# A change to a kernel

A Trainium2 kernel in raw Bass. Each change is traced through the code before it is run; then its result is given, and at the end why.

## The inputs

From the reference program:

~~~python
D_MODEL = 1024
BATCH = 1
SEQ = 128
DEPTH = 2
DEC_BATCH = 1
DEC_SEQ = 1024
PAST_LEN = 128
GRID_W = 64
MLA_HEADS = 6
MLA_Q_RANK = 384
MLA_KV_RANK = 256
MLA_NOPE_DIM = 64
MLA_ROPE_DIM = 32
MLA_V_DIM = 64
MLA_QK_DIM = MLA_NOPE_DIM + MLA_ROPE_DIM
MLA_WIDTH = MLA_HEADS * MLA_V_DIM
FNET_GROUPS = 4
FNET_GROUP_DIM = 64
FNET_WIDTH = FNET_GROUPS * FNET_GROUP_DIM
GQA_HEADS = 6
GQA_KV_HEADS = 2
GQA_HEAD_DIM = 64
GQA_GROUP = GQA_HEADS // GQA_KV_HEADS
GQA_WIDTH = GQA_HEADS * GQA_HEAD_DIM
MIX_WIDTH = MLA_WIDTH + FNET_WIDTH + GQA_WIDTH
IN_SIZES = (MLA_Q_RANK, MLA_KV_RANK, MLA_ROPE_DIM, FNET_WIDTH,
            GQA_WIDTH, GQA_KV_HEADS * GQA_HEAD_DIM, GQA_KV_HEADS * GQA_HEAD_DIM)
IN_WIDTH = sum(IN_SIZES)
D_FF = -(-8 * D_MODEL // (3 * 256)) * 256
ROPE_THETA = 10000.0
EPS = 1e-6
Q_BLOCK = 128
kernel_name = "hybrid_mla_fnet_gqa_diffusion_step"
~~~

The reference program's inputs, by name, type and shape:

~~~text
x_prompt: float32 [1, 128, 1024]
x_sample: float32 [1, 1024, 1024]
cache_mla_ckv: float32 [1, 2, 128, 256]
cache_mla_krope: float32 [1, 2, 128, 32]
cache_gqa_k: float32 [1, 2, 128, 2, 64]
cache_gqa_v: float32 [1, 2, 128, 2, 64]
c: float32 [1, 1024]
c_ctx: float32 [1024]
w_ada: float32 [2, 1024, 6144]
b_ada: float32 [2, 6144]
g_norm1: float32 [2, 1024]
g_norm2: float32 [2, 1024]
w_in: float32 [2, 1024, 1568]
g_q_a: float32 [2, 384]
w_q_up: float32 [2, 384, 576]
g_kv_a: float32 [2, 256]
w_kv_up: float32 [2, 256, 768]
g_q_head: float32 [2, 64]
g_k_head: float32 [2, 64]
w_out: float32 [2, 1024, 1024]
w_ffn_gate: float32 [2, 1024, 2816]
w_ffn_up: float32 [2, 1024, 2816]
w_ffn_down: float32 [2, 2816, 1024]
g_final: float32 [1024]
~~~

## The kernel

This version passes the check below. Parts that the changes do not touch are left out, as marked.

~~~python
from contextlib import ExitStack
import numpy as np
import concourse.bass as bass
from concourse import mybir
F32 = mybir.dt.float32
F32R = mybir.dt.float32r
ALU = mybir.AluOpType
ACT = mybir.ActivationFunctionType
AX_X = mybir.AxisListType.X
P = 128
D_MODEL, DEPTH, EPS = 1024, 2, 1e-6
CTX, LAT, PAST = 128, 1024, 128
T = CTX + LAT
KEYS = CTX + PAST + LAT
KT = KEYS // P
DK = D_MODEL // P
G, GW = 3, T // 3
NOPE, ROPE, VD, HEADS = 64, 32, 64, 6
QR, KVR = 384, 256
D_FF = 2816
CHUNKS = D_FF // (2 * P)
MLA_SCALE = (NOPE + ROPE) ** -0.5
GQA_SCALE = VD ** -0.5
# ... lines 24 to 26 left out
IN_TILES = [("u", 672, 128), ("u", 800, 128), ("cq", 0, 128), ("cq", 128, 128), ("cq", 256, 128),
            ("ckv", 384, 128), ("ckv", 512, 128), ("kr", 640, 32), ("gk", 1312, 128), ("gv", 1440, 128),
            ("gq", 928, 128), ("gq", 1056, 128), ("gq", 1184, 128)]
N_IN, N_DFT, N_QUP, N_KVUP, N_OUT, N_FFN = len(IN_TILES), 2 * (LAT // P), 3, 2, DK, 6 * CHUNKS
U_DFT = N_IN
U_QUP = U_DFT + N_DFT
U_KVUP = U_QUP + N_QUP
U_OUT = U_KVUP + N_KVUP
U_FFN = U_OUT + N_OUT
UNITS = U_FFN + N_FFN
RING, STAGES = 6, 3
def loads_through(u):
    return sum(2 if U_QUP <= v < U_OUT else 1 for v in range(u % STAGES, u + 1, STAGES))
STAGE_LOADS = [loads_through(UNITS - STAGES + s) for s in range(STAGES)]
assert UNITS % RING == 0 and U_FFN % RING == 0 and RING % STAGES == 0
ROW = {"u": 0, "cq": 256, "ckv": 640, "gk": 896, "gq": 1024}
# ... lines 43 to 47 left out
E_K = E_V + KT
KGW, KG = KEYS // 4, 4
EVJ = E_K + 3 * KG
EV_SLOTS = 6
# ... lines 52 to 54 left out
R_DFT = 15
# ... lines 56 to 65 left out
assert len(R_USES) % RO_SLOTS == 0
# ... lines 67 to 70 left out
    total, after = [0] * slots, []
# ... lines 72 to 75 left out
EV_AFTER, EV_TOTAL = store_counts([ev_stores(e) for e in range(EVJ)], EV_SLOTS)
RO_AFTER, RO_TOTAL = store_counts([k for _, _, k in R_USES], RO_SLOTS)
def r_loads(kind, t):
    return {"cq": 1, "ckv": 1, "gk": 6, "gq": 6}.get(kind) or (10 if t == 0 else 8)
RL_AFTER, RL_TOTAL = store_counts([r_loads(k, t) for k, t, _ in R_JOBS], 2)
# ... lines 81 to 86 stand in the diff
    return s % 9 == 8
def chunk_no(s, c=0):
    return 25 * (s // 9) + 3 * (s % 9) + c
# ... lines 90 to 96 left out
def build(nc, a, o):
    ctx = ExitStack()
    with ctx:
# ... lines 100 to 113 left out
        w_hi = keep("w_hi", [P, RING, 1024], F32R)
        w_lo = keep("w_lo", [P, RING, 1024], F32R)
        w_in_st = keep("w_stage", [P, STAGES, 1024])
        wk = keep("wk", [P, 4, GW])
        kst = place("kst", [P, KEYS], F32, at[0] - 4 * GW * 4)
# ... lines 119 to 137 left out
        neg_max = keep("neg_max", [P, TILES])
        exp_sum = keep("exp_sum", [P, TILES])
        exp_inv = keep("exp_inv", [P, TILES])
        ph = at[0]
        def phase(first, *tensors):
            got, off = [], ph + first
# ... lines 144 to 146 left out
            assert off <= room, (tensors[-1][0], off - room)
# ... lines 148 to 161 left out
        qst, vst, mq_hi, mq_lo, mk_hi, mk_lo, mv, gq2, gk2, gk_lo, gv2, pt_hi, pt_lo, o_bot, o_sum = phase(
            0, ("qst", [P, T], F32), ("vst", [P, KT, VD], F32), ("mq_hi", [P, T], F32R), ("mq_lo", [P, T], F32R),
            ("mk_hi", [P, KEYS], F32R), ("mk_lo", [P, KEYS], F32R), ("mv", [P, KT, P], F32R),
            ("gq2", [P, T], F32R), ("gk2", [P, KEYS], F32R), ("gk_lo", [P, KEYS], F32R), ("gv2", [P, KT, P], F32R),
# ... lines 166 to 183 left out
        s_gq = dram("s_gq", (HEADS, VD, T))
        s_gk = dram("s_gk", (2, VD, KEYS))
        s_v = dram("s_v", (KEYS, 8, VD))
        s_cc = dram("s_cc", (KVR, CTX))
        s_mix = dram("s_mix", (16, 64, T))
        def sem(name):
            return ctx.enter_context(nc.semaphore(name))
# ... lines 191 to 197 stand in the diff
        sq_done, stat_mm, stat_y0 = sem("sq_done"), sem("stat_mm"), sem("stat_y0")
        newt_a, newt_b, stat_rs = sem("newt_a"), sem("newt_b"), sem("stat_rs")
        nx_mul, nx_mod, nx_hi, nx_done = sem("nx_mul"), sem("nx_mod"), sem("nx_hi"), sem("nx_done")
        u_loaded, u_split = sem("u_loaded"), sem("u_split")
        ch_mm, ch_hi, ch_lo = sem("ch_mm"), sem("ch_hi"), sem("ch_lo")
        r_loaded = [sem(f"r_loaded{i}") for i in range(2)]
        r_sq, r_dve, r_use = sem("r_sq"), sem("r_dve"), sem("r_use")
        r_stored = [sem(f"r_stored{i}") for i in range(RO_SLOTS)]
        dve_step = sem("dve_step")
        cq_loaded, cq_split, ckv_split = sem("cq_loaded"), sem("cq_split"), sem("ckv_split")
        cache_loaded, cache_stored, ctx_loaded, nat_stored = (
            sem("cache_loaded"), sem("cache_stored"), sem("ctx_loaded"), sem("nat_stored"))
        gv_copied = sem("gv_copied")
        tr_mm, tr_ev = sem("tr_mm"), sem("tr_ev")
        q_loaded, k_loaded, v_loaded = sem("q_loaded"), sem("k_loaded"), sem("v_loaded")
        prep_hi, prep_q, prep_k, prep_v = sem("prep_hi"), sem("prep_q"), sem("prep_k"), sem("prep_v")
        s_mm, max_done, exp_done, inv_done, p_done = (
            sem("s_mm"), sem("max_done"), sem("exp_done"), sem("inv_done"), sem("p_done"))
        t_mm, pt_hi_done, pt_lo_done = sem("t_mm"), sem("pt_hi_done"), sem("pt_lo_done")
        pv_mm, bot_done, o_done, o_stored = sem("pv_mm"), sem("bot_done"), sem("o_done"), sem("o_stored")
        mix_loaded = [sem(f"mix_loaded{i}") for i in range(4)]
        mix_hi, mix_split = sem("mix_hi"), sem("mix_split")
        out_mm, out_add = sem("out_mm"), sem("out_add")
        gate_mm, up_mm, silu_done, act_f, act_h, act_done = (
            sem("gate_mm"), sem("up_mm"), sem("silu_done"), sem("act_f"), sem("act_h"), sem("act_done"))
        down_mm, down_add = sem("down_mm"), sem("down_add")
        pre_loaded, pre_const, pre_ident, pre_tr, pre_vec, pre_silu, pre_tab = (
            sem("pre_loaded"), sem("pre_const"), sem("pre_ident"), sem("pre_tr"), sem("pre_vec"), sem("pre_silu"),
            sem("pre_tab"))
        x_loaded = [sem(f"x_loaded{i}") for i in range(2)]
        x_tr, x_ev_act, x_ev_dve = sem("x_tr"), sem("x_ev_act"), sem("x_ev_dve")
        ada_loaded = [sem(f"ada_loaded{i}") for i in range(ADA_SLOTS)]
        ada_mm, ada_ev = sem("ada_mm"), sem("ada_ev")
        y_mod, y_tr, y_ev_act, y_ev_dve = sem("y_mod"), sem("y_tr"), sem("y_ev_act"), sem("y_ev_dve")
        y_stored = [sem(f"y_stored{i}") for i in range(2)]
# ... lines 233 to 254 left out
        def unit_width(u):
            if u < U_DFT:
                return DK * IN_TILES[u][2]
            if U_QUP <= u < U_KVUP:
                return HEADS * (NOPE + ROPE)
            if U_KVUP <= u < U_OUT:
                return HEADS * (NOPE + VD)
            return 1024
        def wtiles(u, n):
            s = u % RING
            w = unit_width(u) if u < U_FFN else 1024
            return [t[:, s, 0:w].rearrange("p (k n) -> p k n", n=n) for t in (w_hi, w_lo)]
        block = ctx.enter_context(nc.Block())
        settled = {nc.sync: sem("settled_sp"), nc.gpsimd: sem("settled_pool"), nc.tensor: sem("settled_pe")}
        def settle(eng):
            eng.sem_inc(settled[eng], 1)
        @block.sync
        def _(sp):
# ... lines 273 to 302 left out
            with sp.Fori(0, DEPTH) as l:
                def load_unit(u, src, dst_shape=None, c0=0, c1=None):
                    s = u % STAGES
                    sp.wait_ge(unit_split, l * UNITS + u + 1)
                    settle(sp)
                    dst = w_in_st[:, s, c0:c1 or unit_width(u)]
                    if dst_shape:
                        dst = dst.rearrange("p (k n) -> p k n", n=dst_shape)
                    sp.dma_start(dst, src).then_inc(unit_loaded[s], 16)
                def wait_ev_stored(jobs):
# ... lines 313 to 315 left out
                    for s, v in sorted(need.items()):
                        sp.wait_ge(ev_stored[s], l * EV_TOTAL[s] + v)
                        settle(sp)
                def wait_ro_stored(uses):
# ... lines 320 to 322 left out
                    for s, v in sorted(need.items()):
                        sp.wait_ge(r_stored[s], l * RO_TOTAL[s] + v)
                        settle(sp)
                def load_r(r):
                    kind, t, g = R_JOBS[r]
                    s = r % 2
                    if r >= 2:
                        sp.wait_ge(r_dve, l * len(R_JOBS) + r - 1)
                        settle(sp)
                    def get(dst, src):
                        sp.dma_start(dst, src).then_inc(r_loaded[s], 16)
                    if kind in ("cq", "ckv"):
                        if g == 0:
                            first = [x_[0] for x_ in IN_TILES].index(kind)
                            wait_ev_stored(range(G * first, G * (first + (3 if kind == "cq" else 2))))
                        k = 3 if kind == "cq" else 2
                        rows = s_in[ROW[kind]:ROW[kind] + k * P, cols(g)]
                        get(r_raw[:, s, 0:k, :], rows.rearrange("(k p) t -> p k t", p=P))
                    elif kind in ("gk", "gq"):
                        u = [x_[0] for x_ in IN_TILES].index(kind) + t
                        wait_ev_stored([G * u + g])
                        r0 = ROW[kind] + t * P
                        get(r_raw[:, s, 0, :], s_in[r0:r0 + P, cols(g)])
                        for q in range(4):
                            q2 = q ^ 1
                            get(r_raw[32 * q:32 * q + 32, s, 1, :], s_in[r0 + 32 * q2:r0 + 32 * q2 + 32, cols(g)])
                        get(r_raw[:, s, 2:4, :], a["t_rope_gqa"][:, :, cols(g)])
                    else:
                        wait_ev_stored([E_QUP + 5 * g + 3 + t] + ([G * 7 + g] if t else []))
                        r0, n = (0, 8) if t == 0 else (P, 6)
                        get(r_raw[0:16 * n, s, 0, :], s_qr[r0:r0 + 16 * n, cols(g)])
                        for q in range(n):
                            q2 = q ^ 1
                            get(r_raw[16 * q:16 * q + 16, s, 1, :], s_qr[r0 + 16 * q2:r0 + 16 * q2 + 16, cols(g)])
                        get(r_raw[:, s, 2:4, :], a["t_rope_mla"][:, :, cols(g)])
                for u, (_, c0, w) in enumerate(IN_TILES):
                    load_unit(u, w_in_v[l, :, :, c0:c0 + w], w)
# ... lines 360 to 366 stand in the diff
                sp.dma_start(u_raw[:, :, :], s_in[0:256, :].rearrange("(k p) t -> p k t", p=P)).then_inc(u_loaded, 16)
# ... lines 368 to 378 stand in the diff
                    sp.dma_start(w_in_st[:, (U_QUP + k) % STAGES, HEADS * NOPE:HEADS * (NOPE + ROPE)]
                                 .rearrange("p (h n) -> p h n", n=ROPE), w_q_up_v[l, k, :, :, NOPE:])\
                        .then_inc(unit_loaded[(U_QUP + k) % STAGES], 16)
# ... lines 382 to 384 left out
                for k in range(N_KVUP):
                    load_unit(U_KVUP + k, w_kv_up_v[l, k, 0], NOPE, 0, HEADS * NOPE)
                    sp.dma_start(w_in_st[:, (U_KVUP + k) % STAGES, HEADS * NOPE:HEADS * (NOPE + VD)]
                                 .rearrange("p (h n) -> p h n", n=VD), w_kv_up_v[l, k, 1])\
                        .then_inc(unit_loaded[(U_KVUP + k) % STAGES], 16)
                for r in range(R_DFT, R_NORMED):
                    load_r(r)
# ... lines 392 to 396 left out
                for r in range(R_NORMED, len(R_JOBS)):
                    load_r(r)
# ... lines 399 to 414 left out
                wait_ev_stored(range(EVJ - EV_SLOTS, EVJ))
                sp.wait_ge(cache_stored, (l + 1) * 32)
                settle(sp)
                sp.wait_ge(gv_copied, (l + 1) * 16)
                settle(sp)
                sp.wait_ge(nat_stored, (l + 1) * 48)
                settle(sp)
                def load_mla(p, y):
                    sp.wait_ge(prep_q, y)
                    sp.dma_start(qst[0:NOPE, :], s_qn[p]).then_inc(q_loaded, 16)
                    sp.dma_start(qst[NOPE:96, :], s_qrr[p]).then_inc(q_loaded, 16)
                    sp.wait_ge(prep_k, y)
                    sp.dma_start(kst[0:NOPE, :], s_kn[p]).then_inc(k_loaded, 16)
                    sp.dma_start(kst[NOPE:96, :], s_kr).then_inc(k_loaded, 16)
                    sp.wait_ge(prep_v, y)
                    sp.dma_start(vst[:, :, :], s_v.rearrange("(k q) h d -> h q k d", q=P)[p]).then_inc(v_loaded, 16)
                def load_gqa(p, kv, y):
                    sp.wait_ge(prep_q, y)
                    for half in range(2):
                        sp.dma_start(qst[64 * half:64 * half + 64, :], s_gq[p]).then_inc(q_loaded, 16)
                    sp.wait_ge(prep_k, y)
                    for half in range(2):
                        sp.dma_start(kst[64 * half:64 * half + 64, :], s_gk[kv]).then_inc(k_loaded, 16)
                    sp.wait_ge(prep_v, y)
                    sp.dma_start(vst[:, :, :], s_v.rearrange("(k q) h d -> h q k d", q=P)[HEADS + kv])\
                        .then_inc(v_loaded, 16)
                def store_o(p, pi, g):
                    sp.wait_ge(o_done, pi * GROUPS + g + 1)
                    settle(sp)
# ... lines 444 to 447 left out
                def pair(p, kv, last=False):
                    pi = l * PAIRS + p
                    load_gqa(p, kv, pi * 2 + 1)
                    for g in range(3):
                        store_o(p, pi, g)
                    if not last:
                        load_mla(p + 1, pi * 2 + 2)
                    for g in range(3, GROUPS):
                        store_o(p, pi, g)
                with sp.Fori(0, 3) as p:
                    pair(p, 0)
                with sp.Fori(3, 5) as p:
                    pair(p, 1)
                pair(5, 1, last=True)
                sp.wait_ge(o_stored, (l + 1) * PAIRS * GROUPS * 16)
# ... lines 463 to 469 left out
                with sp.Fori(0, CHUNKS) as c:
                    for j in range(6):
                        s = (U_FFN + j) % STAGES
                        sp.wait_ge(unit_split, l * UNITS + c * 6 + U_FFN + j + 1)
                        if j < 4:
                            src = (w_gate_v, w_up_v)[j % 2][l, c, j // 2]
                            dst = w_in_st[:, s, :].rearrange("p (k n) -> p k n", n=P)
                        else:
                            src = w_down_v[l, c, j - 4]
                            dst = w_in_st[:, s, :].rearrange("p (k n) -> p k n", n=512)
                        sp.dma_start(dst, src).then_inc(unit_loaded[s], 16)
# ... lines 481 to 491 left out
        def _(pool):
# ... lines 493 to 496 left out
            with pool.Fori(0, DEPTH) as l:
                def wait_slot_used(u):
                    if u < 0:
                        pool.wait_ge(down_mm, l * (CHUNKS * G * DK))
                    elif u < U_DFT:
                        pool.wait_ge(ev_mm, l * EVJ + G * (u + 1))
                    elif u < U_QUP - 1:
                        pool.wait_ge(dft_used, l * (N_DFT - 1) + u - U_DFT + 1)
                    elif u < U_OUT:
                        pool.wait_ge(ev_mm, l * EVJ + (E_QUP if u < U_QUP else E_V if u < U_KVUP else EVJ))
                    else:
                        pool.wait_ge(out_mm, l * G * DK + G * (u - U_OUT + 1))
                def split_unit(u):
# ... lines 510 to 518 stand in the diff
                    pool.wait_ge(sq_used, n0 + G * DK + 4)
                    for i in range(G * DK):
                        g, k = divmod(i, DK)
                        if k == 0:
# ... lines 523 to 525 left out
                        pool.tensor_tensor(wk[:, i % 4, :], x[:, k, cols(g)], rs[:, g, :], ALU.mult)\
                            .then_inc(nx_mul, 1)
                for u in range(4):
                    split_unit(u)
# ... lines 530 to 545 stand in the diff
                            ins = pool.tensor_tensor(mq_lo[0:96, :], qst[0:96, :], mq_hi[0:96, :].bitcast(F32),
                                                     ALU.subtract)
                        else:
                            pool.wait_ge(p_done, tiles_done)
# ... lines 550 to 596 stand in the diff
                    pair(p)
                pair(5, last=True)
                for u in range(U_OUT + 4, U_FFN + 4):
                    split_unit(u)
                norm_mul(l * (2 * G * DK) + G * DK, l * STATS + STATS - G)
                for u in range(U_FFN + 4, U_FFN + 6):
                    split_unit(u)
                with pool.Fori(1, CHUNKS) as c:
                    for j in range(6):
                        s, st = j, j % STAGES
                        n = l * UNITS + c * 6 + U_FFN + j
                        pool.wait_ge(unit_loaded[st], l * (STAGE_LOADS[st] * 16) + c * (6 // STAGES * 16)
                                     + loads_through(U_FFN + j) * 16)
                        if j < 4:
                            pool.wait_ge((gate_mm, up_mm)[j % 2], l * (CHUNKS * 6) + c * 6 - 6 + 3 * (j // 2 + 1))
                        else:
# ... lines 613 to 619 stand in the diff
                g, k = divmod(i, DK)
                pool.wait_ge(sq_used, (2 * DEPTH + 1) * G * DK + 4)
                pool.wait_ge(stat_rs, DEPTH * STATS + g + 1)
# ... lines 623 to 626 left out
        def _(act):
# ... lines 628 to 657 left out
            with act.Fori(0, DEPTH) as l:
                act.wait_ge(lay_ready, l + 1)
                norm_x(l * STATS, l * (2 * G * DK), 0)
                def store_ev(e, ev):
                    act.wait_ge(ev_done, l * EVJ + e + 1)
# ... lines 663 to 665 left out
                    if e < E_DFT:
                        u, g = divmod(e, G)
                        name, _, w = IN_TILES[u]
                        t = u - [x_[0] for x_ in IN_TILES].index(name)
                        if name == "kr":
                            put(s_qr[6 * ROPE:7 * ROPE, cols(g)], ev[0:ROPE, s, :])
                        elif name == "gv":
                            flat = s_v.rearrange("t h d -> t (h d)")[:, HEADS * VD:8 * VD]
# ... lines 674 to 699 left out
                    elif e < E_K:
                        i = V_ORDER[e - E_V]
                        put(s_v.rearrange("t h d -> t (h d)")[i * P:(i + 1) * P, 0:HEADS * VD], ev[:, s, :])
# ... lines 703 to 706 left out
                def evacuate(e, ev, bank, rows, n, col=0, scale=1.0):
                    s = e % EV_SLOTS
                    act.wait_ge(ev_mm, l * EVJ + e + 1)
                    before = l * EV_TOTAL[s] + (EV_AFTER[e - EV_SLOTS] if e >= EV_SLOTS else 0)
                    act.wait_ge(ev_stored[s], before)
                    nc.scalar.activation(ev[0:rows, s, 0:n], ps[0:rows, bank, col:col + n], ACT.Copy, scale=scale)\
# ... lines 713 to 758 left out
                for r in range(R_DFT):
                    r_root(r)
                    if r + 1 < R_DFT:
# ... lines 762 to 766 left out
                for e in range(E_QUP, E_V):
# ... lines 768 to 770 left out
                    if mt == 2:
                        r_squares(R_DFT + g)
                    if mt == 4:
                        r_root(R_DFT + g)
                        r_store(R_DFT + g)
                for e in range(E_V, EVJ):
# ... lines 777 to 783 left out
                def pair(p):
                    pi = l * PAIRS + p
                    for s in range(TILES + 3):
                        r = s - 2
                        if s - 3 in LAST_OF_GROUP:
                            g = LAST_OF_GROUP.index(s - 3)
                            n = CTX if g % 5 == 4 else 256
                            act.wait_ge(pv_mm, pi * GROUPS + g + 1)
                            act.wait_ge(o_done, pi * GROUPS + g)
                            nc.scalar.activation(o_bot[0:64, 0:n], ps[64:P, 7, 0:n], ACT.Copy).then_inc(bot_done, 1)
                        if 0 <= r < TILES:
                            b, q0 = group_of(r) % 2, P * ((r % 9) % 2)
                            for c, k0, n in chunks_of(r):
                                bank, col = t_place(r, c)
                                act.wait_ge(t_mm, pi * PAIR_CHUNKS + chunk_no(r, c) + 1)
                                if group_of(r) >= 2 and c == 0 and q0 == 0:
                                    act.wait_ge(pv_mm, pi * GROUPS + group_of(r) - 1)
                                nc.scalar.activation(pt_hi[:, b, k0:k0 + n, q0:q0 + P],
                                                     ps[:, bank, col:col + n * P].rearrange("p (k t) -> p k t", t=P),
                                                     ACT.Copy).then_inc(pt_hi_done, 1)
                        if s < TILES:
                            act.wait_ge(max_done, pi * TILES + s + 1)
                            if s >= 2:
                                act.wait_ge(t_mm, pi * PAIR_CHUNKS + chunks_through(s - 2))
                            n = P if is_ctx(s) else T
                            nc.scalar.activation(probs[:, s % 2, 0:n], s_place(s)[:, 0:n], ACT.Exp,
                                                 bias=neg_max[:, s:s + 1], accum_out=exp_sum[:, s:s + 1])\
                                .then_inc(exp_done, 1)
                with act.Fori(0, 5) as p:
                    pair(p)
                pair(5)
# ... lines 815 to 836 left out
        def _(dve):
            nc.vector.memset(ones[:, :], 1.0).then_inc(unit_split, STAGES)
# ... lines 839 to 852 left out
            nc.vector.tensor_tensor(chan_lo[:, :], tab_in[:, 0:256], chan_hi[:, :].bitcast(F32), ALU.subtract)\
                .then_inc(pre_tab, 1)
            nc.vector.tensor_tensor(cseq_lo[:, :, :], tab_in[:, 256:512].rearrange("p (c t) -> p c t", c=2),
                                    cseq_hi[:, :, :].bitcast(F32), ALU.subtract).then_inc(pre_tab, 1)
# ... lines 857 to 882 left out
            def split_norm(n0):
                for i in range(G * DK):
# ... lines 885 to 888 left out
                    nc.vector.tensor_tensor(h_lo[:, k, cols(g)], wk[:, i % 4, :], h_hi[:, k, cols(g)].bitcast(F32),
                                            ALU.subtract).then_inc(nx_done, 1)
            with dve.Fori(0, DEPTH) as l:
                steps = [0]
                def link(ins):
                    steps[0] += 1
                    ins.then_inc(dve_step, 1)
                    dve.wait_ge(dve_step, l * DVE_STEPS + steps[0])
# ... lines 897 to 908 left out
                            out=gs[:, which, :, c], in0=lmod[:, 24 * which + 8:24 * which + 16, c], scalar=1.0,
                            in1=lvec[:, 9 + 8 * which:17 + 8 * which], op0=ALU.add, op1=ALU.mult)
                ins.then_inc(lay_ready, 1)
# ... lines 912 to 917 stand in the diff
                    .then_inc(u_split, 1)
                for i in range(9):
                    dve.wait_ge(ch_hi, l * 9 + i + 1)
                    nc.vector.tensor_tensor(a_lo[:, i, :], ps[:, i % 4, :], a_hi[:, i, :].bitcast(F32), ALU.subtract)\
                        .then_inc(ch_lo, 1)
                def r_job(r):
# ... lines 924 to 931 left out
                    for n, (r_, i, k) in enumerate(R_USES):
# ... lines 933 to 937 left out
                        root_, last = rs[:, r % 3, :], None
                        if kind in ("cq", "ckv"):
                            gain = lvec[:, i:i + 1] if kind == "cq" else lvec[:, 3 + i:4 + i]
                            last = nc.vector.scalar_tensor_tensor(out=out, in0=raw[:, i, :], scalar=gain, in1=root_,
                                                                  op0=ALU.mult, op1=ALU.mult)
                            if kind == "ckv":
                                link(last)
                                last = None
                                for c0, c1, k0 in key_pieces(g):
                                    link(nc.vector.tensor_copy(ckv_hi[:, i, k0:k0 + c1 - c0], out[:, c0:c1]))
                                for c0, c1, k0 in key_pieces(g):
                                    k1 = k0 + c1 - c0
                                    ins = nc.vector.tensor_tensor(ckv_lo[:, i, k0:k1], out[:, c0:c1],
                                                                  ckv_hi[:, i, k0:k1].bitcast(F32), ALU.subtract)
# ... lines 952 to 959 left out
                        if kind in ("gk", "gq", "rope"):
# ... lines 961 to 963 left out
                            last = nc.vector.tensor_tensor(out[0:m, :], raw[0:m, 0, :], raw[0:m, 1, :], ALU.add)
                        if last is not None:
                            last.then_inc(r_use, 1)
                    return last
                def r_end(r):
                    steps_of = [n for n, (r_, _, _) in enumerate(R_USES) if r_ == r]
# ... lines 970 to 975 stand in the diff
                link(nc.vector.tensor_copy(cq_hi[:, :, :], cq_raw[:, :, :]))
                dve.wait_ge(ev_mm, l * EVJ + E_QUP)
                for g in range(G):
                    nc.vector.tensor_tensor(cq_lo[:, :, cols(g)], cq_raw[:, :, cols(g)],
                                            cq_hi[:, :, cols(g)].bitcast(F32), ALU.subtract).then_inc(cq_split, 1)
                for r in range(R_DFT, R_NORMED):
# ... lines 982 to 986 left out
                for i in range(2):
                    dve.wait_ge(tr_mm, l * 8 + i + 1)
                    link(nc.vector.tensor_copy(ckv_hi[:, i, CTX:CTX + PAST], ps[:, 6 + i, 0:P]))
                    nc.vector.tensor_tensor(ckv_lo[:, i, CTX:CTX + PAST], ps[:, 6 + i, 0:P],
                                            ckv_hi[:, i, CTX:CTX + PAST].bitcast(F32), ALU.subtract)\
# ... lines 992 to 1003 left out
                    if i == 0:
                        dve.wait_ge(nat_stored, l * 48)
                    nc.vector.tensor_copy(nat_out[:, c0:c0 + w], ps[:, 6 + i % 2, 0:w]).then_inc(tr_ev, 1)
# ... lines 1007 to 1016 stand in the diff
                            nc.vector.tensor_reduce(neg_max[:, s:s + 1], s_place(s)[:, 0:n], AX_X, ALU.max,
                                                    negate=True).then_inc(max_done, 1)
                        if 1 <= s <= TILES:
                            inverse(pi, s - 1)
                        if s - 3 in LAST_OF_GROUP:
                            g = LAST_OF_GROUP.index(s - 3)
                            n = CTX if g % 5 == 4 else 256
                            dve.wait_ge(bot_done, pi * GROUPS + g + 1)
                            dve.wait_ge(o_stored, (pi * GROUPS + g) * 16)
                            nc.vector.tensor_tensor(o_sum[0:64, 0:n], ps[0:64, 7, 0:n], o_bot[0:64, 0:n], ALU.add)\
                                .then_inc(o_done, 1)
                        if 0 <= r < TILES:
                            b, q0 = group_of(r) % 2, P * ((r % 9) % 2)
                            for c, k0, n in chunks_of(r):
                                bank, col = t_place(r, c)
                                dve.wait_ge(pt_hi_done, pi * PAIR_CHUNKS + chunk_no(r, c) + 1)
                                nc.vector.tensor_tensor(
                                    pt_lo[:, b, k0:k0 + n, q0:q0 + P],
                                    ps[:, bank, col:col + n * P].rearrange("p (k t) -> p k t", t=P),
                                    pt_hi[:, b, k0:k0 + n, q0:q0 + P].bitcast(F32), ALU.subtract)\
# ... lines 1037 to 1043 stand in the diff
                    nc.vector.tensor_copy(h_hi[:, k, cols(g)], wk[:, i % 4, :]).then_inc(mix_hi, 1)
                    dve.wait_ge(mix_hi, l * G * DK + i + 1)
                    nc.vector.tensor_tensor(h_lo[:, k, cols(g)], wk[:, i % 4, :], h_hi[:, k, cols(g)].bitcast(F32),
                                            ALU.subtract).then_inc(mix_split, 1)
# ... lines 1048 to 1060 left out
                with dve.Fori(0, CHUNKS) as c:
                    for j in range(6):
# ... lines 1063 to 1071 left out
                        nc.vector.tensor_tensor(act_lo[:, t, cols(g)], wk[:, 2 + j % 2, :],
                                                act_hi[:, t, cols(g)].bitcast(F32), ALU.subtract).then_inc(act_done, 1)
# ... lines 1074 to 1078 left out
                assert steps[0] == DVE_STEPS, steps[0]
# ... lines 1080 to 1087 left out
        def _(pe):
            def mm3(out, wh, wl, xh, xl, first, last):
                nc.tensor.matmul(out, wh, xh, start=first, stop=False)
                nc.tensor.matmul(out, wh, xl, start=False, stop=False)
                return nc.tensor.matmul(out, wl, xh, start=False, stop=last)
# ... lines 1093 to 1125 left out
            with pe.Fori(0, DEPTH) as l:
                def unit(u, n):
                    pe.wait_ge(unit_split, l * UNITS + u + 1 + STAGES)
                    return wtiles(u, n)
                sum_squares(l * (2 * G * DK))
                for u, (name, _, w) in enumerate(IN_TILES):
                    wh, wl = unit(u, w)
                    for g in range(G):
# ... lines 1134 to 1136 left out
                        if e >= 6:
                            pe.wait_ge(ev_done, l * EVJ + e - 5)
# ... lines 1139 to 1149 left out
                        ins.then_inc(ev_mm, 1)
                pe.wait_ge(u_split, l + 1)
                pe.wait_ge(ev_done, l * EVJ + E_DFT)
# ... lines 1153 to 1170 left out
                ins.then_inc(ev_mm, 1)
# ... lines 1172 to 1181 left out
                for i in range(N_DFT):
                    wh, wl = unit(U_DFT + i, 512)
                    for f in range(2):
                        ah, al = a_part(1 + i // 2, f, i % 2)
                        for half in range(2):
                            ins = mm3(ps[:, 2 * f + half, :], ah, al, wh[:, half, :], wl[:, half, :],
                                      i == 0, i == N_DFT - 1)
                            if i == N_DFT - 1:
                                ins.then_inc(ev_mm, 2)
                    if i < N_DFT - 1:
                        ins.then_inc(dft_used, 1)
                    if i < R_DFT:
                        r_stat(i)
                uq = [unit(U_QUP + k, HEADS * (NOPE + ROPE)) for k in range(N_QUP)]
                for e in range(E_QUP, E_V):
# ... lines 1197 to 1199 left out
                    if e < E_QUP + 4:
                        pe.wait_ge(ev_done, l * EVJ + E_DFT + 1 + 2 * (e % 4 + 1))
                    else:
                        pe.wait_ge(ev_done, l * EVJ + e - 3)
# ... lines 1204 to 1208 left out
                    ins.then_inc(ev_mm, 1)
                    if mt == 4:
                        r_stat(R_DFT + g)
                pe.wait_ge(cache_loaded, (l + 1) * 48)
                for i, (c0, w) in enumerate(((0, P), (P, P), (256, ROPE), (288, P))):
                    if i >= 2:
                        pe.wait_ge(tr_ev, l * 8 + i - 1)
                        settle(pe)
                    nc.tensor.transpose(ps[0:w, 6 + i % 2, 0:P], cache_in[:, c0:c0 + w], ident[:, :]).then_inc(tr_mm, 1)
                uk = [unit(U_KVUP + k, HEADS * (NOPE + VD)) for k in range(N_KVUP)]
                for e in range(E_V, EVJ):
                    pe.wait_ge(ev_done, l * EVJ + e - 3)
                    if e < E_K:
# ... lines 1222 to 1224 left out
                        for k in range(N_KVUP):
                            wh, wl = (t[:, 0, HEADS * NOPE:] for t in uk[k])
                            ins = mm3(ps[:, e % 4, 0:HEADS * VD], ckv_hi[:, k, ks], ckv_lo[:, k, ks], wh, wl,
# ... lines 1228 to 1235 left out
                    ins.then_inc(ev_mm, 1)
                pe.wait_ge(ctx_loaded, (l + 1) * 48)
                for i, w in enumerate((P, P, ROPE, P)):
                    pe.wait_ge(tr_ev, l * 8 + 3 + i)
                    settle(pe)
                    nc.tensor.transpose(ps[:, 6 + i % 2, 0:w], ctx_in[0:w, i, :], ident[0:w, 0:w]).then_inc(tr_mm, 1)
                pe.wait_ge(ev_done, (l + 1) * EVJ)
                pe.wait_ge(tr_ev, (l + 1) * 8)
                settle(pe)
                def pair(p):
                    pi = l * PAIRS + p
                    for s in range(TILES + 3):
                        mla = s < 9
                        if s < TILES:
                            t = s % 9
                            if t == 0:
                                y = pi * 2 + (0 if mla else 1)
                                pe.wait_ge(prep_q, y + 1)
                                pe.wait_ge(prep_k, y + 1)
                            if s >= 2:
                                pe.wait_ge(exp_done, pi * TILES + s - 1)
# ... lines 1257 to 1260 left out
                            for c0, n, k0 in parts:
# ... lines 1262 to 1264 left out
                                if mla:
                                    ins = mm3(out, mq_hi[0:96, qs], mq_lo[0:96, qs], mk_hi[0:96, ks], mk_lo[0:96, ks],
                                              True, True)
                                else:
                                    nc.tensor.matmul(out, gq2[:, qs], gk2[:, ks], start=True, stop=False)
                                    ins = nc.tensor.matmul(out, gq2[0:64, qs], gk_lo[0:64, ks], start=False, stop=True)
                            ins.then_inc(s_mm, 1)
                        if s - 3 in LAST_OF_GROUP:
                            g = LAST_OF_GROUP.index(s - 3)
# ... lines 1274 to 1276 left out
                            pe.wait_ge(o_done, pi * GROUPS + g)
                            if 0 <= s - 3 < TILES - 0 and s - 3 + 1 < TILES and s >= 3:
                                pe.wait_ge(pt_lo_done, pi * PAIR_CHUNKS + chunks_through(s - 3))
                            v2 = mv if g < 5 else gv2
# ... lines 1281 to 1286 left out
                            ins.then_inc(pv_mm, 1)
                        r = s - 2
                        if 0 <= r < TILES:
                            pe.wait_ge(p_done, pi * TILES + r + 1)
                            for c, k0, n in chunks_of(r):
                                bank, col = t_place(r, c)
                                if c == 0 and s - 1 < TILES:
                                    pe.wait_ge(exp_done, pi * TILES + s)
                                if c == 1 and r >= 1:
                                    pe.wait_ge(pt_lo_done, pi * PAIR_CHUNKS + chunks_through(r - 1))
                                if c == 2 and s - 3 in LAST_OF_GROUP:
                                    pe.wait_ge(o_done, pi * GROUPS + LAST_OF_GROUP.index(s - 3) + 1)
# ... lines 1299 to 1322 left out
                with pe.Fori(0, CHUNKS) as c:
                    c6 = l * (CHUNKS * 6) + c * 6
                    c24 = l * (CHUNKS * G * DK) + c * (G * DK)
                    def ffn_unit(j, n):
                        pe.wait_ge(unit_split, l * UNITS + c * 6 + U_FFN + j + 1 + STAGES)
# ... lines 1328 to 1418 left out
~~~

## The check

Each version is built for the chip and then run in the instruction-level simulator with its race detector on. The run must end, and the outputs must be finite and agree with the reference within bounds. A version can fail by a data race, a semaphore race, a deadlock, NaN or inf, wrong values, a read of memory that it has not written, or a refusal by the build. The simulator fills memory that was never written with NaN and refuses most reads of bytes that still belong to an earlier tile. The race detector takes semaphore waits and drains, with what follows from them, as order. Queue order serves between TensorE's matmuls and transposes, except in the row-tile case below; on another engine it does not order a compute instruction's write after an earlier compute instruction's read, whatever the distance. It also counts as data races, when nothing orders them, two engines on one PSUM bank and 32-partition quadrant, reads included; two matmuls from different row tiles of one tiling mode into one bank and quadrant; and two Pool instructions in which different Q7 cores both read or both write the same 16 partitions, the cores being counted from each operand's start partition. A wait on an engine's compute instruction covers its earlier compute instructions. Most reads of SBUF or PSUM bytes last written under another tensor's name are refused, padding included.

## Change 1, to the kernel above

~~~diff
--- before.py
+++ after.py
@@ -81,6 +81,7 @@
 TILES, GROUPS = 18, 10
 LAST_OF_GROUP = [9 * h + e for h in range(2) for e in (1, 3, 5, 7, 8)]
 PAIRS = HEADS
+PREP_AT = (3, 5, 7)
 T_CHUNKS = [(0, 3), (3, 4), (7, 2)]
 V_ORDER = [0] + list(range(2, KT)) + [1]
 def is_ctx(s):
@@ -191,7 +192,7 @@
         unit_loaded = [sem(f"unit_loaded{i}") for i in range(STAGES)]
         unit_hi = sem("unit_hi")
         unit_split = sem("unit_split")
-        dft_used = sem("dft_used")
+        dft_hi, dft_used = sem("dft_hi"), sem("dft_used")
         ev_mm, ev_done = sem("ev_mm"), sem("ev_done")
         ev_stored = [sem(f"ev_stored{i}") for i in range(EV_SLOTS)]
         lay_ready, sq_used = sem("lay_ready"), sem("sq_used")
@@ -360,7 +361,7 @@
                 sp.dma_start(s_v[CTX:CTX + PAST, HEADS:8, :], a["cache_gqa_v"][0, l]).then_inc(gv_copied, 16)
                 def load_dft(i):
                     load_unit(U_DFT + i, a["t_seq"][i // 2, :, i % 2, :])
-                for i in range(STAGES):
+                for i in range(RING):
                     load_dft(i)
                 wait_ev_stored(range(0, 2 * G))
                 sp.wait_ge(ev_mm, l * EVJ + E_DFT)
@@ -368,11 +369,10 @@
                 wait_ev_stored(range(E_DFT - EV_SLOTS, E_DFT))
                 load_r(0)
                 load_r(1)
-                for i in range(STAGES, N_DFT):
+                for i in range(RING, N_DFT):
                     load_dft(i)
-                    if i - 1 < R_DFT:
-                        load_r(i - 1)
-                for r in range(N_DFT - 1, R_DFT):
+                    load_r(i - RING + 2)
+                for r in range(N_DFT - RING + 2, R_DFT):
                     load_r(r)
                 for k in range(N_QUP):
                     load_unit(U_QUP + k, w_q_up_v[l, k, :, :, 0:NOPE], NOPE, 0, HEADS * NOPE)
@@ -510,9 +510,13 @@
                     s, st, w = u % RING, u % STAGES, unit_width(u)
                     pool.wait_ge(unit_loaded[st], l * (STAGE_LOADS[st] * 16) + loads_through(u) * 16)
                     wait_slot_used(u - RING)
-                    settle(pool)
-                    pool.tensor_copy(w_hi[:, s, 0:w], w_in_st[:, st, 0:w]).then_inc(unit_hi, 1)
-                    pool.wait_ge(unit_hi, l * UNITS + u + 1)
+                    if U_DFT <= u < U_QUP:
+                        pool.wait_ge(dft_hi, l * N_DFT + u - U_DFT + 1)
+                    else:
+                        n = l * (UNITS - N_DFT) + (u if u < U_DFT else u - N_DFT)
+                        settle(pool)
+                        pool.tensor_copy(w_hi[:, s, 0:w], w_in_st[:, st, 0:w]).then_inc(unit_hi, 1)
+                        pool.wait_ge(unit_hi, n + 1)
                     pool.tensor_tensor(w_lo[:, s, 0:w], w_in_st[:, st, 0:w], w_hi[:, s, 0:w].bitcast(F32),
                                        ALU.subtract).then_inc(unit_split, 1)
                 def norm_mul(n0, stat0):
@@ -530,16 +534,7 @@
                 norm_mul(l * (2 * G * DK), l * STATS)
                 for u in range(4, U_OUT + 4):
                     split_unit(u)
-                def prep_steps(mla, pi, y):
-                    pairs_done = pi * TILES + (9 if mla == "next" else 0)
-                    groups_done = pi * GROUPS + (5 if mla == "next" else 0)
-                    rows = 96 if mla else P
-                    qh, kh, v2 = (mq_hi, mk_hi, mv) if mla else (gq2, gk2, gv2)
-                    def q_high():
-                        pool.wait_ge(q_loaded, (y + 1) * 32)
-                        pool.wait_ge(s_mm, pairs_done)
-                        settle(pool)
-                        pool.tensor_copy(qh[0:rows, :], qst[0:rows, :]).then_inc(prep_hi, 1)
+                def low_steps(mla, y):
                     def q_low(tiles_done=0):
                         pool.wait_ge(prep_hi, y * 3 + 1)
                         if mla:
@@ -550,47 +545,31 @@
                             ins = pool.tensor_tensor(gq2[64:P, :], qst[64:P, :], gq2[64:P, :].bitcast(F32),
                                                      ALU.subtract)
                         ins.then_inc(prep_q, 1)
-                    def k_high():
-                        pool.wait_ge(k_loaded, (y + 1) * 32)
-                        settle(pool)
-                        pool.tensor_copy(kh[0:rows, :], kst[0:rows, :]).then_inc(prep_hi, 1)
-                    def k_low():
+                        pool.wait_ge(prep_q, y + 1)
+                    def k_low(tiles_done=0):
                         pool.wait_ge(prep_hi, y * 3 + 2)
-                        lo, n = (mk_lo, 96) if mla else (gk_lo, 64)
-                        pool.tensor_tensor(lo[0:n, :], kst[0:n, :], kh[0:n, :].bitcast(F32), ALU.subtract)\
+                        lo, n, hi = (mk_lo, 96, mk_hi) if mla else (gk_lo, 64, gk2)
+                        pool.tensor_tensor(lo[0:n, :], kst[0:n, :], hi[0:n, :].bitcast(F32), ALU.subtract)\
                             .then_inc(prep_k, 1)
-                    def v_high():
-                        pool.wait_ge(v_loaded, (y + 1) * 16)
-                        pool.wait_ge(pv_mm, groups_done)
-                        settle(pool)
-                        pool.tensor_copy(v2[:, :, 0:VD], vst[:, :, :]).then_inc(prep_hi, 1)
-                    def v_low():
+                    def v_low(tiles_done=0):
                         pool.wait_ge(prep_hi, y * 3 + 3)
+                        v2 = mv if mla else gv2
                         pool.tensor_tensor(v2[:, :, VD:P], vst[:, :, :], v2[:, :, 0:VD].bitcast(F32), ALU.subtract)\
                             .then_inc(prep_v, 1)
-                    return [q_high, q_low, k_high, k_low, v_high, v_low]
-                for step in prep_steps("first", l * PAIRS, l * 12):
+                    return q_low, k_low, v_low
+                for step in low_steps(True, l * 12):
                     step()
                 def pair(p, last=False):
                     pi = l * PAIRS + p
-                    steps = {0: prep_steps("", pi, pi * 2 + 1),
-                             1: [] if last else prep_steps("next", pi, pi * 2 + 2)}
+                    steps = [low_steps(False, pi * 2 + 1), () if last else low_steps(True, pi * 2 + 2)]
                     for s in range(TILES):
                         pool.wait_ge(inv_done, pi * TILES + s + 1)
                         settle(pool)
                         n = P if is_ctx(s) else T
                         pool.tensor_scalar(probs[:, s % 2, 0:n], probs[:, s % 2, 0:n], exp_inv[:, s:s + 1], 1.0,
                                            ALU.mult, ALU.mult).then_inc(p_done, 1)
-                        todo = steps[s // 9]
-                        if todo and s % 9 >= 1:
-                            step = todo.pop(0)
-                            if step.__name__ == "q_low":
-                                step(pi * TILES + s + 1)
-                                pool.wait_ge(prep_q, pi * 2 + (2 if s < 9 else 3))
-                                settle(pool)
-                            else:
-                                step()
-                    assert not steps[0] and not steps[1]
+                        if s % 9 in PREP_AT and steps[s // 9]:
+                            steps[s // 9][PREP_AT.index(s % 9)](pi * TILES + s + 1)
                 with pool.Fori(0, 3) as p:
                     pair(p)
                 with pool.Fori(3, 5) as p:
@@ -613,7 +592,7 @@
                             pool.wait_ge(down_mm, l * (CHUNKS * G * DK) + c * (G * DK) - 8 + 4 * (j - 3))
                         settle(pool)
                         pool.tensor_copy(w_hi[:, s, :], w_in_st[:, st, :]).then_inc(unit_hi, 1)
-                        pool.wait_ge(unit_hi, n + 1)
+                        pool.wait_ge(unit_hi, l * (UNITS - N_DFT) + c * 6 + U_FFN - N_DFT + j + 1)
                         pool.tensor_tensor(w_lo[:, s, :], w_in_st[:, st, :], w_hi[:, s, :].bitcast(F32),
                                            ALU.subtract).then_inc(unit_split, 1)
             for i in range(G * DK):
@@ -912,6 +891,17 @@
                 for g in range(G):
                     newton(l * STATS + g, g)
                 split_norm(l * (2 * G * DK))
+                def dft_high(i):
+                    u = U_DFT + i
+                    st, before = u % STAGES, u - RING
+                    dve.wait_ge(unit_loaded[st], l * (STAGE_LOADS[st] * 16) + loads_through(u) * 16)
+                    if before < U_DFT:
+                        dve.wait_ge(ev_mm, l * EVJ + G * (before + 1))
+                    else:
+                        dve.wait_ge(dft_used, l * (N_DFT - 1) + before - U_DFT + 1)
+                    nc.vector.tensor_copy(w_hi[:, u % RING, :], w_in_st[:, st, :]).then_inc(dft_hi, 1)
+                for i in range(RING):
+                    dft_high(i)
                 dve.wait_ge(u_loaded, (l + 1) * 16)
                 link(nc.vector.tensor_copy(u_hi[:, :, :], u_raw[:, :, :]))
                 nc.vector.tensor_tensor(u_lo[:, :, :], u_raw[:, :, :], u_hi[:, :, :].bitcast(F32), ALU.subtract)\
@@ -970,6 +960,8 @@
                     dve.wait_ge(r_use, l * len(R_USES) + steps_of[-1] + 1)
                     nc.vector.memset(eps_t[:, 3:4], 0.0).then_inc(r_dve, 1)
                 for r in range(R_DFT):
+                    if 1 <= r <= N_DFT - RING:
+                        dft_high(RING + r - 1)
                     r_job(r)
                     r_end(r)
                 dve.wait_ge(cq_loaded, (l + 1) * 16)
@@ -1007,10 +999,31 @@
                 def inverse(pi, s):
                     dve.wait_ge(exp_done, pi * TILES + s + 1)
                     nc.vector.reciprocal(exp_inv[:, s:s + 1], exp_sum[:, s:s + 1]).then_inc(inv_done, 1)
-                def pair(p):
+                def high_steps(mla, tiles_done, groups_done, y):
+                    rows = 96 if mla else P
+                    qh, kh, v2 = (mq_hi, mk_hi, mv) if mla else (gq2, gk2, gv2)
+                    def q_high():
+                        dve.wait_ge(q_loaded, (y + 1) * 32)
+                        dve.wait_ge(s_mm, tiles_done)
+                        nc.vector.tensor_copy(qh[0:rows, :], qst[0:rows, :]).then_inc(prep_hi, 1)
+                    def k_high():
+                        dve.wait_ge(k_loaded, (y + 1) * 32)
+                        nc.vector.tensor_copy(kh[0:rows, :], kst[0:rows, :]).then_inc(prep_hi, 1)
+                    def v_high():
+                        dve.wait_ge(v_loaded, (y + 1) * 16)
+                        dve.wait_ge(pv_mm, groups_done)
+                        nc.vector.tensor_copy(v2[:, :, 0:VD], vst[:, :, :]).then_inc(prep_hi, 1)
+                    return q_high, k_high, v_high
+                for step in high_steps(True, l * PAIRS * TILES, l * PAIRS * GROUPS, l * 12):
+                    step()
+                def pair(p, last=False):
                     pi = l * PAIRS + p
+                    steps = [high_steps(False, pi * TILES, pi * GROUPS, pi * 2 + 1),
+                             () if last else high_steps(True, pi * TILES + 9, pi * GROUPS + 5, pi * 2 + 2)]
                     for s in range(TILES + 3):
                         r = s - 2
+                        if s < TILES and s % 9 + 1 in PREP_AT and steps[s // 9]:
+                            steps[s // 9][PREP_AT.index(s % 9 + 1)]()
                         if s < TILES:
                             dve.wait_ge(s_mm, pi * TILES + s + 1)
                             n = P if is_ctx(s) else T
@@ -1037,7 +1050,7 @@
                                     .then_inc(pt_lo_done, 1)
                 with dve.Fori(0, 5) as p:
                     pair(p)
-                pair(5)
+                pair(5, last=True)
                 for i in range(G * DK):
                     g, k = divmod(i, DK)
                     dve.wait_ge(mix_loaded[i % 4], l * (G * DK // 4 * 16) + (i // 4 + 1) * 16)
~~~

### Trace

1. The hunks, in order.
 - `PREP_AT = (3, 5, 7)` is added.
 - Semaphore `dft_hi` is added.
 - SP loads six DFT units (`range(RING)`) before `u_raw`, then `load_dft(6..15)`, each followed by `load_r(i - 4)`, then `load_r(12..14)`.
 - Pool `split_unit`: for `U_DFT <= u < U_QUP` the high copy is gone and `dft_hi` is awaited; `unit_hi` is renumbered.
 - Pool `low_steps` keeps the low halves (mq_lo, gq2[64:P], mk_lo, gk_lo, mv/gv2 right half), run after tiles 3, 5, 7 of each nine.
 - The FFN `unit_hi` wait is renumbered.
 - DVE gains `dft_high` (w_in_st to w_hi), six before `u_loaded`, ten inside the r loop.
 - DVE gains `high_steps` (mq_hi, gq2, mk_hi, gk2, mv, gv2) at s%9 = 2, 4, 6, and `pair(5, last=True)`.

2. Constants. `N_IN` = 13, `N_DFT` = 16, so U_DFT = 13, U_QUP = 29, U_KVUP = 32, U_OUT = 34, U_FFN = 42. RING is 6, STAGES 3. `unit_split` starts at 3, so `load_unit(u)` waits until unit u-3 is split.

3. Can the six early loads block SP for ever? `load_dft(3)`, u = 16, needs unit 13 split. Pool's split of 13 waits `dft_hi` 1, which DVE gives in `for i in range(RING): dft_high(i)`, ahead of `dve.wait_ge(u_loaded, ...)`. That first copy waits for the load of 13 and `ev_mm` 3*(7+1) = 24. `load_dft(5)` needs unit 15 split, hence `dft_high(2)` and `ev_mm` 30. `dft_high(5)`, u = 18, waits `ev_mm` 39, all input units done. PE's printed waits there are `unit_split` and ACT's `ev_done`; `split_norm` precedes the new copies on DVE, and the stores of those evacuations are issued by ACT, not by SP. SP then reaches `u_raw`. No cycle.

4. The r loop on DVE. At r = 1, `dft_high(6)`: u = 19, before = 13, waits `dft_used` 1, which is DFT matmul 0. PE needs `u_split` and the channel results for it, given by DVE before the loop, and unit 13 split. SP issues `load_dft(6)` after `load_r(1)`; it needs unit 16 split, covered by the first six highs. Middle trip r = 5: `dft_high(10)` needs `load_dft(10)`, which needs unit i = 7 split, whose high ran at r = 2, and follows `load_r(5)` in SP, which waits `r_dve` for job 3. It needs `dft_used` 5, DFT i = 4, queued behind `r_stat(3)`, whose input was loaded earlier. Then `r_job(5)` needs `r_stat(5)`, behind DFT i = 5, split from the first six. Last trip r = 10: `dft_high(15)` needs `load_dft(15)`, issued after `load_r(10)` and before `load_r(11)`; it needs i = 12, high at r = 7, and `dft_used` 10. Closed. `range(N_DFT - RING + 2, R_DFT)` = 12..14, so each of the 15 jobs is loaded once. The bodies of the ACT helpers are left out, but the steps DVE waits on lie at most one job ahead of what it has finished.

5. Is `w_hi` written while something still uses the slot? Slot 1 for u = 13 last held unit 7: Pool wrote high, waited `unit_hi`, read it for low, incremented `unit_split`; PE waited `unit_split` and gave `ev_mm`; DVE waits that. Units with before >= 13 chain the same way through `dft_used`. Going back, Pool writes high of u = 29 (slot 5, previously DVE's u = 23) after it waited for the `dft_hi` of 23 and for `dft_used`. Is `w_in_st` overwritten under DVE's read? SP reloads only after Pool's split, which waited `dft_hi`. The same chain keeps the next increments of `unit_loaded[st]` behind DVE's wait, so no partial count of another load can satisfy it.

6. `unit_hi` counts. Per layer UNITS - 16 copies. Unit 12 waits 13; u = 29 gives n = 13, wait 14, correct. u = 47 waits 32. FFN c = 1, j = 0 waits 6 + 42 - 16 + 1 = 33, correct. Layer 1 starts at UNITS - 16. Correct. The new Pool path drops `settle` before `tensor_tensor`; waits directly ahead of an engine instruction already serve as order in the printed low copies, and this tensor_tensor carries `unit_split`.

7. First preparation. DVE's `mq_hi` write lies in phase memory that earlier stages used. It waits `q_loaded` (l*12+1)*32. SP issues that load after the last `ev_stored`, `cache_stored`, `gv_copied` and `nat_stored` 48. Those cover PE (`ev_mm`, then ACT's evacuation, then store), ACT, and DVE's last `tr_ev` copies. Pool's low writes follow `prep_hi`, so they inherit that order. The source lines `qst`, `kst`, `vst` are written by DMA under those names before DVE reads. `kst` lies on `wk`; it is reloaded only after `prep_k`, and Pool's `prep_k` follows DVE's read through `prep_hi`.

8. Attention counts. y runs l*12, then 2pi+1 and 2pi+2, skipping the last, so 12 per layer, and `prep_hi` rises by 3 each: pair 0 GQA waits 4, 5, 6; next MLA 7, 8, 9; pair 5 GQA of layer 0 has y = 11 and waits 34, 35, 36; layer 1 starts at 37. DVE's order q, k, v matches.

9. Reuse of targets. gq2 at DVE s = 2 waits `s_mm` pi*18, all scores of the previous pair. gk2 at s = 4 has only `k_loaded` of its own, but the earlier DVE wait on `s_mm` precedes it. mq_hi at s = 11 waits pi*18+9, after the nine MLA tiles. gv2 at s = 6 waits `pv_mm` pi*10; mv at s = 15 waits pi*10+5, and PE issues that fifth group at s = 11. The low targets mk_lo, gk_lo, mq_lo take the order from DVE through `prep_hi`. PE's printed waits on `prep_q` and `prep_k` cover both halves; its wait on `prep_v` stands in a part left out.

10. Deadlock in a pair. DVE at s = 2 needs the GQA load; SP issues it after group 9 of the previous pair, done at DVE s = 20. Pool's tile 3 preparation needs DVE s = 2. v is low at Pool tile 7. SP's `load_mla` comes after `store_o(2)`, whose `o_done` DVE gives at s = 8, and after `prep_v`, whose high came at s = 6. DVE needs that load at s = 11. PE at s = 9 needs Pool tiles 3 and 5; at the next pair's s = 0, tiles 12 and 14. All needs point backwards. The last pair skips MLA on SP, Pool and DVE alike.

11. Pool cores. The GQA `q_low` starts at partition 64, so its cores differ from those of the preceding full-width `tensor_scalar`. It keeps `pool.wait_ge(p_done, tiles_done)` with pi*18+s+1, the tile just issued, and the new `pool.wait_ge(prep_q, y + 1)` stops the next Pool instruction until it ends. The other low steps start at partition 0, same cores per partition. The Trainium skill's GPSIMD Engine Reference says consecutive Pool instructions are no barrier between cores; these two waits are what the check's rule on different Q7 cores that both read or both write the same 16 partitions demands.

12. Legality. The new DVE copies are SBUF to SBUF, one tensor input, fp32 to float32r as in `h_hi`; start partitions are 0. Nothing touches PSUM. The local name `steps` in DVE's `pair` hides the counter only inside `pair`, where `link` is not called; `link` keeps its own closure, so `DVE_STEPS` still matches. No SBUF is added.

13. Weighing. No fault was found. The riskiest new access is DVE's write of `w_hi` inside the r loop, a slot shared with Pool and PE; it is closed by `dve.wait_ge(dft_used, l * (N_DFT - 1) + before - U_DFT + 1)` with the load order of step 4. Remaining risk lies in unprinted waits. The forecast is a pass.

Verdict before the run: it passes the check (chance of passing: 86 in 100).

### Result

The version passed the check.

## Why change 1 passed

A near version deadlocked:

~~~text
DeadlockException: Deadlock detected!
simulate(): machine quiescent with 6 timeline(s) still parked — deadlock:
  Core 0: DVE waits for SP, SP waits for DVE.
  The program has branches, so an instruction said to be still to come may never run.
  Core 0: DVE is stuck at I-5684 (RegisterAlu, just before kernel.py:903): unit_loaded2 (Sem102) is 80 and must be >= 96. SP I-237 (DMACopy, kernel.py:312) adds 16 on each pass of its loop, and SP is stuck in that loop at I-430; 17 more instructions would add to it.
[cut]
~~~

From that version to this one:

~~~diff
--- before.py
+++ after.py
@@ -362,5 +362,5 @@
                 def load_dft(i):
                     load_unit(U_DFT + i, a["t_seq"][i // 2, :, i % 2, :])
-                for i in range(STAGES):
+                for i in range(RING):
                     load_dft(i)
                 wait_ev_stored(range(0, 2 * G))
@@ -370,9 +370,8 @@
                 load_r(0)
                 load_r(1)
-                for i in range(STAGES, N_DFT):
+                for i in range(RING, N_DFT):
                     load_dft(i)
-                    if i - 1 < R_DFT:
-                        load_r(i - 1)
-                for r in range(N_DFT - 1, R_DFT):
+                    load_r(i - RING + 2)
+                for r in range(N_DFT - RING + 2, R_DFT):
                     load_r(r)
                 for k in range(N_QUP):
~~~

The easiest place to break was DVE taking over the DFT high copies. Its in-order stream now has six of them before `u_loaded`, and ten more inside the r loop, while SP's `load_r(r)` waits on DVE's `r_dve`. The line that keeps it right is `for i in range(RING): load_dft(i)`, before any `load_r`. After it, each `load_dft(i)` is followed by only `load_r(i - RING + 2)`.

The near version issued three DFT loads, then `load_dft(3)` and `load_r(2)`. The latter waits for `r_dve` 1, which needs job 0. DVE reaches job 0 only after `dft_high(4)`, which is u = 17. Its wait is 16 × (loads of 2, 5, 8, 11, 14, 17) = 96, and the message shows `unit_loaded2` at 80: the loads up to unit 14's had come, and unit 17's had not. The message names the DVE wait and says SP waits for DVE. That SP's wait is the one in `load_r(2)` is likely, by recount.

The second hunk matters too. With the old pace `load_dft(6)` would follow `load_r(4)`, which needs `r_dve` 3, while DVE needs unit 19 before job 1 (not run alone). Now it follows `load_r(1)`. The rule: a load must not queue behind a wait that its own consumer can meet only after that load.

On a chip. No chip run of this version is shown, and a pass in the simulator leaves that open.

The trace in hindsight. The forecast was right. Steps 3 and 4 decided it, by running SP's load order against DVE's `dft_high` order at both ends and in the middle; the near version's deadlock lies exactly there. Step 4 rested partly on left-out ACT helper bodies, step 9 on an unprinted `prep_v` wait, and step 6 closed the dropped `settle` by likeness to other low copies. The pass settles these for the simulator only.

To carry over. When an engine takes over consuming a DMA stream, recount the issuing queue: each load must be issued before any wait on progress that the consumer makes only after that load. Check the first batch and the steady-state offset separately.
